# A change to a kernel

A Trainium2 kernel in raw Bass. Each change is traced through the code before it is run; then its result is given, and at the end why.

## The inputs

From the reference program:

~~~python
D_MODEL = 1024
BATCH = 1
SEQ = 512
DEPTH = 1
GRID_W = 64
NA_HEADS = 8
NA_HEAD_DIM = 64
NA_WIDTH = NA_HEADS * NA_HEAD_DIM
NA_WIN_ROWS = 8
NA_WIN_COLS = 16
DIFF_HEADS = 4
DIFF_HEAD_DIM = 64
DIFF_V_DIM = 2 * DIFF_HEAD_DIM
DIFF_QK = DIFF_HEADS * 2 * DIFF_HEAD_DIM
DIFF_WIDTH = DIFF_HEADS * DIFF_V_DIM
MIX_WIDTH = NA_WIDTH + DIFF_WIDTH
IN_WIDTH = 3 * NA_WIDTH + 2 * DIFF_QK + DIFF_WIDTH
IN_SPLITS = (NA_WIDTH, 2 * NA_WIDTH, 3 * NA_WIDTH, 3 * NA_WIDTH + DIFF_QK, 3 * NA_WIDTH + 2 * DIFF_QK)
ATTN_BLOCK = 128
T5_BUCKETS = 32
T5_MAX_DIST = 128
PEER_HEADS = 8
PEER_NKEYS = 128
PEER_N = PEER_NKEYS * PEER_NKEYS
PEER_DKEY = 256
PEER_TOPK = 16
PEER_CHUNK = 128
LN_EPS = 1e-5
DN_ALPHA = (2.0 * DEPTH) ** 0.25
DN_BETA = (8.0 * DEPTH) ** -0.25
NEG_BIG = -1e30
kernel_name = "hybrid_natten_diffattn_peer_encoder"
_drawn_inputs = setup_inputs
def setup_inputs(seed: int = 0) -> dict:
    key = jax.random.key(seed)
    ks = jax.random.split(key, 24)
    nrm = jax.random.normal
    f32 = jnp.float32
    d = D_MODEL
    return {
        "x": nrm(ks[0], (BATCH, SEQ, d), f32),
        "c": nrm(ks[1], (BATCH, d), f32),
        "w_ada": nrm(ks[2], (DEPTH, d, 6 * d), f32) * (0.2 * d ** -0.5),
        "b_ada": nrm(ks[3], (DEPTH, 6 * d), f32) * 0.01,
        "w_in": nrm(ks[4], (DEPTH, d, IN_WIDTH), f32) * d ** -0.5,
        "w_out": nrm(ks[5], (DEPTH, MIX_WIDTH, d), f32) * (MIX_WIDTH ** -0.5 * DN_BETA),
        "na_rpb": nrm(ks[6], (DEPTH, NA_HEADS, 2 * NA_WIN_ROWS - 1, 2 * NA_WIN_COLS - 1), f32) * 0.1,
        "t5_bias": nrm(ks[7], (T5_BUCKETS, DIFF_HEADS), f32) * 0.1,
        "lambda_q1": nrm(ks[8], (DEPTH, DIFF_HEAD_DIM), f32) * 0.1,
        "lambda_k1": nrm(ks[9], (DEPTH, DIFF_HEAD_DIM), f32) * 0.1,
        "lambda_q2": nrm(ks[10], (DEPTH, DIFF_HEAD_DIM), f32) * 0.1,
        "lambda_k2": nrm(ks[11], (DEPTH, DIFF_HEAD_DIM), f32) * 0.1,
        "diff_subln": 1.0 + 0.02 * nrm(ks[12], (DEPTH, DIFF_V_DIM), f32),
        "ln1_g": 1.0 + 0.02 * nrm(ks[13], (DEPTH, d), f32),
        "ln1_b": 0.02 * nrm(ks[14], (DEPTH, d), f32),
        "w_query": nrm(ks[15], (DEPTH, d, PEER_HEADS * PEER_DKEY), f32) * d ** -0.5,
        "sub_keys": nrm(ks[16], (DEPTH, 2, PEER_NKEYS, PEER_DKEY // 2), f32) * (PEER_DKEY // 2) ** -0.5,
        "expert_down": nrm(ks[17], (DEPTH, PEER_N, d), f32) * d ** -0.5,
        "expert_up": nrm(ks[18], (DEPTH, PEER_N, d), f32) * DN_BETA,
        "ln2_g": 1.0 + 0.02 * nrm(ks[19], (DEPTH, d), f32),
        "ln2_b": 0.02 * nrm(ks[20], (DEPTH, d), f32),
    }
def setup_inputs(seed=0):
    import zlib
    import numpy as np
    out = dict(_drawn_inputs(seed))
    spreads = {}
    factors = {'na_rpb': 2.71,
     'lambda_k1': 4.971,
     'lambda_q2': 5.427,
     'diff_subln': 2.797,
     'ln2_g': 2.835,
     'ln2_b': 2.949}
    for name, (base, spread) in spreads.items():
        noise = np.random.default_rng([zlib.crc32(name.encode()), seed]).standard_normal(out[name].shape)
        drawn = base * np.exp(spread * noise) if base else spread * noise
        out[name] = __import__('jax').numpy.asarray(drawn.astype(out[name].dtype))
    for name, factor in factors.items():
        out[name] = (out[name] * factor).astype(out[name].dtype)
    return out
~~~

## The kernel

This version passes the check below. Parts that the changes do not touch are left out, as marked.

~~~python
import math
from contextlib import ExitStack
import numpy as np
import concourse.bass as bass
from concourse import mybir
F32 = mybir.dt.float32
U32 = mybir.dt.uint32
ALU = mybir.AluOpType
ACT = mybir.ActivationFunctionType
AX_X = mybir.AxisListType.X
P = 128
D = 1024
SEQ = 512
TILES = SEQ // P
KB = D // P
HALF = 512
GRID_W = 64
GRID_H = SEQ // GRID_W
NA_HEADS, DH = 8, 64
WIN_ROWS, WIN_COLS = 8, 16
RPB_R, RPB_C = 2 * WIN_ROWS - 1, 2 * WIN_COLS - 1
DIFF_HEADS = 4
T5_BUCKETS, T5_MAX_DIST = 32, 128
PEER_HEADS, NKEYS, TOPK = 8, 128, 16
LN_EPS = 1e-5
ALPHA = 2.0 ** 0.25
LAMBDA_INIT = 0.8 - 0.6 * math.exp(-0.0)
NEG_BIG = -1e30
REMOVED = -3.4e38
T5_SPAN = SEQ + 3 * (P // 8)
T5_COPIES = P // GRID_H
COLS = P // GRID_H
OCTET = 8 * GRID_H
NEAR = [[0, 1, 2, 3], [2, 3, 4, 1], [4, 5, 6, 3], [4, 5, 6, 7]]
WINDOW = 4 * OCTET
NA_ROW = NA_HEADS * RPB_R * 8
BANKS, ATT_BANKS = 6, 8
WSLOTS = 5
HEADS = TILES * PEER_HEADS
SETS = HEADS * TOPK
ADA_CHUNKS, IN_CHUNKS = 12, 6
ADA_FIRST = 4
IN_ORDER = [2, 5, 3, 4, 0, 1]
STREAM = [("ada", i) for i in range(ADA_FIRST)]
for _i in range(IN_CHUNKS):
    STREAM += [("proj", IN_ORDER[_i])] + [("ada", i) for i in range(ADA_FIRST + 2 * _i, min(ADA_FIRST + 2 * _i + 2, ADA_CHUNKS))]
CHUNKS = len(STREAM)
HEAD_ORDER = [0, 1, 8, 2, 3, 9, 4, 5, 10, 6, 7, 11]
ATT = [(t, h) for t in range(TILES) for h in HEAD_ORDER]
STREAM_LOADS = [len(range(i, CHUNKS, WSLOTS)) for i in range(WSLOTS)]
NA_SLOT = 0
T5_SLOT = 3
OUT_SLOT = [2, 4]
QUERY_SLOT = [1, 0] + OUT_SLOT
PLACES = 8
QUARTER = 4
UP_LAG = QUARTER + 3
FIRST_UP = 14
def maps_of(a):
    return 1 if ATT[a][1] < NA_HEADS else 2
NA_TABLE = [0, 1, 1, 0]
NA_LOAD = [0, 1, 1, 2]
def key_blocks(a):
    return WINDOW // P if ATT[a][1] < NA_HEADS else SEQ // P
def octet_runs(t):
    near = NEAR[t]
    return [(near[0], 4, 0)] if t in (0, TILES - 1) else [(near[0], 3, 0), (near[3], 1, 3)]
FIRST_TILE = {16: [("mix_t", (0, 0)), ("mix_t", (0, 1)), ("out", (0, 0))], 17: [("out", (0, 1))],
              25: [("u_first", (0,)), ("u_first", (1,))],
              26: [("query", (0, 0, 0, 1))], 27: [("query", (0, 1, 0, 1))], 28: [("query", (0, 2, 0, 1))],
              29: [("query", (0, 3, 0, 1))], 30: [("key_scores", (0, 0))]}
LN_FIRST = {18: (0,), 19: (1,), 20: (2, 3, 4), 21: (5,), 22: (6, 7)}
CHOOSE_FIRST = {32 + i: (i // 8, 2 * (i % 8)) for i in range(16)}
def phase_a_groups():
    g = [("cols", ()), ("rpb_cols", ())]
    g += [("na_table", (j,)) for j in range(4)]
    g += [("h_act" if k % 3 == 1 else "h_dve", (k,)) for k in range(KB)]
    for n, (kind, i) in enumerate(STREAM[ADA_FIRST:]):
        g += [(kind, (n + ADA_FIRST, i, b)) for b in range(4 if kind == "proj" else 1)]
        if n == 0:
            g += [("t5_line", (s,)) for s in range(2)]
            g += [("keys_t", ())]
    for a in range(len(ATT) + 3):
        if a < len(ATT):
            g += [("scores", (a, m)) for m in range(maps_of(a))]
        if 2 <= a < len(ATT) + 2:
            g += [("probs_t", (a - 2,))]
        if a >= 3:
            g += [("values", (a - 3,))]
        g += FIRST_TILE.get(a, [])
    g += [("mix_t", (1, s)) for s in range(2)] + [("out", (1, 0))]
    g += [("u_t", (0, s)) for s in range(2)]
    g += [("query", (1, b, 0, 1)) for b in range(4)] + [("key_scores", (1, 0))]
    return g
HEAD_AT = [(t, h) for pair in range(2) for half in range(2) for t in (2 * pair, 2 * pair + 1)
           for h in range(4 * half, 4 * half + 4)]
POS_OF = {th: p for p, th in enumerate(HEAD_AT)}
FIRST_GROUPS = phase_a_groups()
SCHEDULE = [(0, 1, [("out", (1, 1))]), (14, 1, [("mix_t", (2, s)) for s in range(2)]),
            (22, 4, [("u_t", (1, s)) for s in range(2)]),
            (24, 4, [("query", (0, b, 1, 1)) for b in range(4)]), (34, 1, [("key_scores", (0, 1))]),
            (35, 4, [("query", (1, b, 1, 1)) for b in range(4)]), (45, 1, [("key_scores", (1, 1))]),
            (46, 2, [("out", (2, s)) for s in range(2)]),
            (56, 1, [("mix_t", (3, 0))]), (59, 1, [("mix_t", (3, 1))]), (62, 1, [("out", (3, s)) for s in range(2)]),
            (80, 2, [("query", (2, b, 0, 2)) for b in range(4)]), (98, 1, [("key_scores", (2, t)) for t in range(2)]),
            (100, 1, [("query", (3, b, 0, 2)) for b in range(4)]), (133, 1, [("key_scores", (3, t)) for t in range(2)]),
            (172, 1, [("u_t", (t, s)) for t in (2, 3) for s in range(2)]),
            (178, 1, [("query", (0, b, 2, 2)) for b in range(4)]), (212, 1, [("key_scores", (0, t)) for t in (2, 3)]),
            (214, 1, [("query", (1, b, 2, 2)) for b in range(4)]), (248, 1, [("key_scores", (1, t)) for t in (2, 3)]),
            (250, 1, [("query", (2, b, 2, 2)) for b in range(4)]),
            (284, 1, [("key_scores", (2, 2))]), (324, 1, [("key_scores", (2, 3))]),
            (326, 1, [("query", (3, b, 2, 2)) for b in range(4)]), (360, 1, [("key_scores", (3, t)) for t in (2, 3)])]
EVAC_AFTER = 3
LN_FROM = {1: 21, 2: 88, 3: 168}
ADD_AT = {8: (1, 0), 20: (1, 1), 60: (2, 0), 65: (2, 1), 81: (3, 0), 89: (3, 1)}
RESIDUAL_AFTER = {12: 0, 16: 1, 28: 2}
WEIGHED = [max(QUARTER * (n + 1), 13) for n in range(HEADS * QUARTER - 1)]
STEPS = {}
for _first, _rate, _groups in SCHEDULE:
    _steps = [(g, k) for g in _groups for k in (range(KB) if g[0] in ("query", "out") else (None,))]
    for _n, _step in enumerate(_steps):
        STEPS.setdefault(_first + _n // _rate, []).append(_step)
def ended_at(slot):
    return [g for g, k in STEPS.get(slot, []) if k in (None, KB - 1)]
GROUPS = FIRST_GROUPS + [g for i in range(SETS) for g in ended_at(i)]
INDEX = {g: i for i, g in enumerate(GROUPS)}
ON_DVE = ("cols", "rpb_cols", "h_dve", "ada", "scores", "values", "out")
FIRST_ATTENTION = INDEX[("scores", (0, 0))]
LAST_ATTENTION = INDEX[("values", (len(ATT) - 1,))]
def query_of(c, t):
    return next(("query", (c, 3, first, n)) for first, n in ((t, 1), (t - t % 2, 2))
                if ("query", (c, 3, first, n)) in INDEX)
def bank_at(g):
    if FIRST_ATTENTION <= g <= LAST_ATTENTION:
        return (g - FIRST_ATTENTION) % ATT_BANKS
    return g % BANKS if g < len(FIRST_GROUPS) else 4 + g % 2
def before_in_bank(g):
    return next((i for i in range(g - 1, -1, -1) if bank_at(i) == bank_at(g)), None)
def gather_order():
    order, ups = [], 0
    for at in range(SETS):
        order.append(("down", at))
        for _ in range(2):
            if at >= FIRST_UP and ups <= at - UP_LAG:
                order.append(("up", ups))
                ups += 1
    order += [("up", at) for at in range(ups, SETS)]
    return order
GATHERS = gather_order()
PLACE_OF, LAST_USE, USES = {}, {}, {}
_held = [[] for _ in range(PLACES)]
for _n, _g in enumerate(GATHERS):
    _place = _n % PLACES if _n < PLACES else min(range(PLACES), key=lambda p: GATHERS.index(_held[p][-1]))
    PLACE_OF[_g] = _place
    LAST_USE[_g] = _held[_place][-1] if _held[_place] else None
    _held[_place].append(_g)
    USES[_g] = len(_held[_place])
def at_head(a, head):
    return a[:, head * TOPK:(head + 1) * TOPK]
def evacuated(g):
    on_dve = GROUPS[g][0] in ON_DVE
    return on_dve, sum((GROUPS[i][0] in ON_DVE) == on_dve for i in range(g + 1))
FIRST_PROJ = INDEX[("proj", (STREAM.index(("proj", IN_ORDER[0])), IN_ORDER[0], 0))]
LAST_PROJ = INDEX[("proj", (STREAM.index(("proj", IN_ORDER[-1])), IN_ORDER[-1], 3))]
LAST_ADA = INDEX[("ada", (STREAM.index(("ada", ADA_CHUNKS - 1)), ADA_CHUNKS - 1, 0))]
EVAC = [evacuated(g) for g in range(len(GROUPS))]
EVACS_DVE = sum(on_dve for on_dve, _ in EVAC)
EVACS_ACT = len(EVAC) - EVACS_DVE
MAPS_BEFORE = [sum(maps_of(b) for b in range(a)) for a in range(len(ATT) + 1)]
DIFFS_BEFORE = [sum(maps_of(b) == 2 for b in range(a)) for a in range(len(ATT) + 1)]
def build(nc, x, c, w_ada, b_ada, w_in, w_out, na_rpb, t5_bias, lambda_q1, lambda_k1, lambda_q2,
          lambda_k2, diff_subln, ln1_g, ln1_b, w_query, sub_keys, expert_down, expert_up,
          ln2_g, ln2_b, na_place, t5_place, out):
    ctx = ExitStack()
    with ctx:
        def sb(name, shape, dt=F32):
            return ctx.enter_context(nc.sbuf_tensor(name, shape, dt))
        def sem(name):
            return ctx.enter_context(nc.semaphore(name))
        x_sb = sb("x_sb", [P, TILES, D])
        region_q, region_w = 16 * HALF, WSLOTS * KB * HALF
        big = sb("big", [P, region_q + region_w + 2 * D + KB * SEQ + 4096])
        at = region_q + region_w
        ln_tmp = big[:, at:at + 2 * D].rearrange("p (a d) -> p a d", a=2)
        region_h = big[:, at + 2 * D:at + 2 * D + KB * SEQ]
        misc = big[:, at + 2 * D + KB * SEQ:at + 2 * D + KB * SEQ + 4096]
        region_qw = big[:, 0:region_q + region_w]
# ... lines 188 to 210 left out
        keys_nat = region_qw[:, 6144:6144 + 2 * P].rearrange("p (a k) -> p a k", a=2)
        mix_t = region_qw[:, 7168:8192].rearrange("p (k s) -> p k s", k=KB)
        diag = region_qw[:, 0:2048].rearrange("p (r m) -> p r m", r=TOPK)
        ln1_rows = region_qw[:, 2048:4096].rearrange("p (a d) -> p a d", a=2)
        u_t = region_qw[:, 4096:6144].rearrange("p (k s) -> p k s", k=KB)
        dots = region_qw[:, 6144:6656]
        gate_arg = sb("gate_arg", [P, PEER_HEADS * TILES * TOPK])
# ... lines 218 to 239 left out
        probs_t = misc[:, 3072:4096].rearrange("p (r k s) -> p r k s", r=2, k=4)
        key_scores = misc[:, 0:2048].rearrange("p (t h n) -> p t h n", t=2, h=4)
        query_t = misc[:, 2048:3072].rearrange("p (b s) -> p b s", b=4)
        scratch = misc[:, 3072:3808]
# ... lines 244 to 266 left out
        pair = [ctx.enter_context(nc.psum_tensor(f"pair{i}", [P, D], F32)) for i in range(4)]
        bank = [pair[i // 2][:, (i % 2) * HALF:(i % 2 + 1) * HALF] for i in range(ATT_BANKS)]
        u_cur = pair[3]
        def bank_of(g):
            return spare_bank if GROUPS[g] == ("h_dve", (6,)) else bank[bank_at(g)]
        mod_ps = pair[3][:, 0:2 * KB]
        spare_bank = pair[3][:, HALF:D]
        na_scr = nc.dram_tensor("na_scr", [GRID_W * 4 * NA_ROW], F32, kind="Internal")
        t5_scr = nc.dram_tensor("t5_scr", [DIFF_HEADS * T5_COPIES * D], F32, kind="Internal")
# ... lines 276 to 291 left out
        pe_group = sem("pe_group")
        act_evac = sem("act_evac")
        dve_evac = sem("dve_evac")
        ones_set = sem("ones_set")
        consts = sem("consts")
# ... lines 297 to 334 left out
        def _(sp):
# ... lines 336 to 338 left out
            def chunk_used(n):
                kind, i = STREAM[n]
                if n < ADA_FIRST:
                    sp.wait_ge(mod_summed, 1)
                elif kind == "ada":
                    sp.wait_ge(ada_summed, i + 1)
                else:
                    sp.wait_ge(pe_group, INDEX[("proj", (n, i, 3))] + 1)
            def load_chunk(n):
                kind, i = STREAM[n]
                src = (w_ada if kind == "ada" else w_in)[0, :, i * HALF:(i + 1) * HALF]
                if n >= WSLOTS:
                    chunk_used(n - WSLOTS)
                sp.dma_start(w_slot[n % WSLOTS], src.rearrange("(k p) n -> p k n", p=P))\
                  .then_inc(w_in_slot[n % WSLOTS], 16)
# ... lines 354 to 367 left out
            def load_na_bias(i, t):
                for r in range(GRID_H):
                    sp.dma_start(na_bias[r::GRID_H, i, :, :, :].rearrange("p o h s -> p (o h) s"),
                                 bass.AP(na_scr, t * COLS * 4 * NA_ROW + (GRID_H - 1 - r) * 8,
                                         [[4 * NA_ROW, COLS], [RPB_R * 8, 4 * NA_HEADS], [1, OCTET]]))\
                      .then_inc(na_bias_in[NA_LOAD[t]], 16)
# ... lines 374 to 387 left out
            for i, slot in reversed(list(enumerate(OUT_SLOT))):
                chunk_used(last_chunk[slot])
                sp.dma_start(w_slot[slot], w_out[0, :, i * HALF:(i + 1) * HALF]
                             .rearrange("(k p) n -> p k n", p=P)).then_inc(w_in_slot[slot], 16)
            sp.wait_ge(dve_evac, EVAC[INDEX[("scores", (ATT.index((0, NA_HEADS - 1)), 0))]][1])
            for i, v in enumerate((ln1_g, ln1_b)):
                sp.dma_start(ln1_first[:, i, :], v[0].partition_broadcast(P)).then_inc(ln1_in, 16)
            sp.wait_ge(u_ready, 1)
            load_na_bias(0, 3)
            sp.wait_ge(dve_evac, EVAC[INDEX[("scores", (len(ATT) - 1, maps_of(len(ATT) - 1) - 1))]][1])
            for i, v in enumerate((ln1_g, ln1_b)):
                sp.dma_start(ln1_rows[:, i, :], v[0].partition_broadcast(P)).then_inc(ln1_in, 16)
            sp.dma_start(w_slot[QUERY_SLOT[1]], w_query[0, :, HALF:D].rearrange("(k p) n -> p k n", p=P))\
              .then_inc(w_in_slot[QUERY_SLOT[1]], 16)
            def load_query(c, last_use):
                sp.wait_ge(pe_group, INDEX[last_use] + 1)
                sp.dma_start(w_slot[QUERY_SLOT[c]], w_query[0, :, c * HALF:(c + 1) * HALF]
                             .rearrange("(k p) n -> p k n", p=P)).then_inc(w_in_slot[QUERY_SLOT[c]], 16)
# ... lines 406 to 417 left out
        def _(pool):
            steps = [0]
            def link(ins):
                steps[0] += 1
                ins.then_inc(pool_step, 1)
                pool.wait_ge(pool_step, steps[0])
# ... lines 424 to 445 left out
            def wait_for_place(gather):
                before = LAST_USE[gather]
                if before is None:
                    return
                kind, at = before
                if kind == "down":
                    pool.wait_ge(dot_done, at + 1)
                else:
                    pool.wait_ge(up_done, at + 1)
            last = len(ATT) - 1
            pool.wait_ge(dve_evac, EVAC[INDEX[("values", (last,))]][1])
            pool.wait_ge(pe_group, INDEX[("values", (last,))] + 1)
            for n, gather in enumerate(GATHERS):
# ... lines 459 to 467 left out
        def _(pe):
            def product(ps, pairs):
                last = None
                for i, (a, b) in enumerate(pairs):
                    last = nc.tensor.matmul(ps, a, b, start=(i == 0), stop=(i == len(pairs) - 1))
                return last
            def mod_columns(n):
                pe.wait_ge(ada_summed, n + 1)
                for b in range(4):
                    last = nc.tensor.matmul(mod_ps[:, 4 * n + b:4 * n + b + 1], first_sum[:, n, b * P:(b + 1) * P],
                                            ones[:, 0:1], start=True, stop=True)
                return last
            pe.wait_ge(consts, 2)
            def wait_for_bank(g):
                before = before_in_bank(g)
                if before is not None and GROUPS[g] != ("h_dve", (6,)):
                    on_dve, count = EVAC[before]
                    pe.wait_ge(dve_evac if on_dve else act_evac, count)
            def query_weights(c, first, n):
                loads = 1 if c < 2 else 2
                slot = QUERY_SLOT[c]
                pe.wait_ge(w_in_slot[slot], 16 * (STREAM_LOADS[slot] + loads))
                for t in range(first, first + n):
                    src = ("u_first", (1,)) if (c, t) == (0, 0) else ("u_t", (t, 1))
                    pe.wait_ge(act_evac, EVAC[INDEX[src]][1])
            def query_part(ps, c, b, first, n, k):
                lo = (first % 2) * P
                src = u_t[:, k, lo:lo + n * P] if (c, first) != (0, 0) else qk_t[:, k + 4 * (k // 4), P:2 * P]
                return nc.tensor.matmul(ps[:, 0:n * P], w_slot[QUERY_SLOT[c]][:, k, b * P:(b + 1) * P],
                                        src, start=(k == 0), stop=(k == KB - 1))
            def u_columns(ps, t, s):
                pe.wait_ge(u_ready, t + 1)
                for i in range(4):
                    k = 4 * s + i
                    last = nc.tensor.transpose(ps[:, i * P:(i + 1) * P], u_sb[:, t, k * P:(k + 1) * P], ident[:, :])
                return last
            def mix_columns(ps, t, s):
                pe.wait_ge(mixed_ready, t + 1)
                for i in range(4):
                    k = 4 * s + i
                    last = nc.tensor.transpose(ps[:, i * P:(i + 1) * P], mixed[:, t, k * P:(k + 1) * P], ident[:, :])
                return last
            def out_part(ps, t, s, k):
                if k == 0:
                    pe.wait_ge(act_evac, EVAC[INDEX[("mix_t", (t, 1))]][1])
                    if t == 0:
                        pe.wait_ge(w_in_slot[OUT_SLOT[s]], 16 * (STREAM_LOADS[OUT_SLOT[s]] + 1))
                src = qk_t[:, k + 4 * (k // 4), 0:P] if t == 0 else mix_t[:, k, :]
                return nc.tensor.matmul(ps[:, :], src, w_slot[OUT_SLOT[s]][:, k, :], start=(k == 0), stop=(k == KB - 1))
            def key_products(ps, c, t):
                lo = (t % 2) * P
                pe.wait_ge(act_evac, EVAC[INDEX[query_of(c, t)]][1])
                for i in range(4):
                    src = query_t[:, i, lo:lo + P] if (c, t) != (0, 0) else query_first[:, i, :]
                    last = nc.tensor.matmul(ps[:, i * P:(i + 1) * P], src, keys_t[:, i % 2, :], start=True, stop=True)
                return last
            for g, (kind, args) in enumerate(FIRST_GROUPS):
                ps = bank_of(g)
                wait_for_bank(g)
# ... lines 527 to 533 left out
                elif kind == "na_table":
                    j, = args
                    if j == 0:
                        pe.wait_ge(place_in, 16)
                        pe.wait_ge(dve_evac, EVAC[INDEX[("rpb_cols", ())]][1])
                    half, heads = j // 2, slice((j % 2) * NA_ROW // 16, (j % 2 + 1) * NA_ROW // 16)
                    rows = ps[:, 0:NA_ROW // 2].rearrange("p (m e) -> p m e", e=8)
# ... lines 541 to 564 left out
                elif kind == "proj":
                    n, which, b = args
                    if g == FIRST_PROJ:
                        pe.wait_ge(act_evac, EVAC[INDEX[("h_act", (KB - 1,))]][1])
                        pe.wait_ge(dve_evac, EVAC[INDEX[("h_dve", (KB - 2,))]][1])
                    if b == 0:
                        pe.wait_ge(w_in_slot[n % WSLOTS], 16 * (n // WSLOTS + 1))
                    w = w_slot[n % WSLOTS]
                    if which % 3 == 2:
                        last = product(ps[:, :], [(h_t[:, k, b * P:(b + 1) * P], w[:, k, :]) for k in range(KB)])
                    else:
                        last = product(ps[:, :], [(w[:, k, b * P:(b + 1) * P], h_t[:, k, :]) for k in range(KB)])
                elif kind == "scores":
                    a, m = args
                    t, h = ATT[a]
                    if h < NA_HEADS:
                        part, q_at, k_at = (h % 2) * DH, h // 2, 4 + h // 2
                    else:
                        part, q_at, k_at = m * DH, 8 + h - NA_HEADS, 12 + h - NA_HEADS
                    if g == FIRST_ATTENTION:
                        pe.wait_ge(act_evac, EVAC[LAST_PROJ][1])
                    query = qk_t[part:part + DH, q_at, t * P:(t + 1) * P]
                    if h >= NA_HEADS:
                        last = product(ps[:, :], [(query, qk_t[part:part + DH, k_at, :])])
                    else:
                        for first, n, at in octet_runs(t):
                            last = nc.tensor.matmul(ps[:, at * OCTET:(at + n) * OCTET], query,
                                                    qk_t[part:part + DH, k_at, first * OCTET:(first + n) * OCTET],
                                                    start=True, stop=True)
                elif kind == "probs_t":
                    a, = args
                    if maps_of(a) == 1:
                        pe.wait_ge(exp_done, MAPS_BEFORE[a + 1])
                    else:
                        pe.wait_ge(diff_done, DIFFS_BEFORE[a + 1])
                    src = na_probs[:, a % 3, :] if maps_of(a) == 1 else diff_probs[:, 0, :]
                    for k in range(key_blocks(a)):
                        last = nc.tensor.transpose(ps[:, k * P:(k + 1) * P], src[:, k * P:(k + 1) * P], ident[:, :])
                elif kind == "values":
                    a, = args
                    t, h = ATT[a]
                    pe.wait_ge(act_evac, EVAC[INDEX[("probs_t", (a,))]][1])
                    lo, n = (h * DH, DH) if h < NA_HEADS else (HALF + (h - NA_HEADS) * P, P)
                    if h >= NA_HEADS:
                        last = product(ps[:, 0:n], [(probs_t[:, a % 2, k, :], v_sb[:, k, lo:lo + n]) for k in range(4)])
                    elif t in (0, TILES - 1):
                        last = product(ps[:, 0:n], [(probs_t[:, a % 2, k, :], v_sb[:, NEAR[t][2 * k] // 2, lo:lo + n])
                                                    for k in range(2)])
                    else:
                        if (t, h) == (1, 0):
                            pe.wait_ge(beside_ready, 4)
                        last = product(ps[:, 0:n], [(probs_t[:, a % 2, 0, :], v_sb[:, t, lo:lo + n]),
                                                    (probs_t[:, a % 2, 1, :], v_beside[:, t - 1, lo:lo + n])])
                elif kind == "mix_t":
                    last = mix_columns(ps, *args)
                elif kind == "out":
                    for k in range(KB):
                        last = out_part(ps, *args, k)
                elif kind == "u_t":
                    last = u_columns(ps, *args)
                elif kind == "u_first":
                    last = u_columns(ps, 0, *args)
                elif kind == "query":
                    c, b, first, n = args
                    if b == 0:
                        query_weights(c, first, n)
                    for k in range(KB):
                        last = query_part(ps, c, b, first, n, k)
                elif kind == "key_scores":
                    last = key_products(ps, *args)
                last.then_inc(pe_group, 1)
                if kind == "h_dve" and args[0] == 6:
                    for n in range(ADA_FIRST):
                        last = mod_columns(n)
                    last.then_inc(mod_summed, 1)
            firsts_act = sum(not EVAC[g][0] for g in range(len(FIRST_GROUPS)))
            pe.wait_ge(act_evac, firsts_act)
            pe.wait_ge(dve_evac, sum(EVAC[g][0] for g in range(len(FIRST_GROUPS))))
            for at in range(SETS):
                t, h = HEAD_AT[at // TOPK]
                j = at % TOPK
                if t >= 2 and h == 0 and j == 0:
                    pe.wait_ge(sums_read, 2 * (t - 1))
                place = PLACE_OF["up", at]
                pe.wait_ge(diag_done, at + 1)
                pe.wait_ge(place_in_use[place], 16 * USES["up", at])
                for s in range(2):
                    last = nc.tensor.matmul(pair[t % 2][:, s * HALF:(s + 1) * HALF], diag[:, j, :],
                                            places[place][:, s * HALF:(s + 1) * HALF],
                                            start=(h == 0 and j == 0), stop=(h == PEER_HEADS - 1 and j == TOPK - 1))
                last.then_inc(up_done, 1)
                for group, k in STEPS.get(at, []):
                    kind, args = group
                    g = INDEX[group]
                    if k in (None, 0):
                        wait_for_bank(g)
                    if kind == "query":
                        if (args[1], k) == (0, 0):
                            query_weights(args[0], args[2], args[3])
                        last = query_part(bank_of(g), *args, k)
                    elif kind == "out":
                        last = out_part(bank_of(g), *args, k)
                    elif kind == "mix_t":
                        last = mix_columns(bank_of(g), *args)
                    elif kind == "u_t":
                        last = u_columns(bank_of(g), *args)
                    else:
                        last = key_products(bank_of(g), *args)
                    if k in (None, KB - 1):
                        last.then_inc(pe_group, 1)
        @block.scalar
        def _(act):
            nc.scalar.dma_start(na_place_sb, na_place).then_inc(place_in, 16)
            for r in range(GRID_H):
                nc.scalar.dma_start(x_sb[r::GRID_H, :, :], x[0, r * GRID_W:(r + 1) * GRID_W, :]
                                    .rearrange("(t p) d -> p t d", p=COLS)).then_inc(x_in, 16)
            nc.scalar.dma_start(t5_place_sb, t5_place).then_inc(t5_in, 16)
            nc.scalar.dma_start(t5_lhs, t5_bias).then_inc(t5_in, 16)
            nc.scalar.dma_start(keys_nat, sub_keys[0].rearrange("a n k -> n a k")).then_inc(keys_in, 16)
            act.wait_ge(dve_evac, EVAC[INDEX[("cols", ())]][1])
            nc.scalar.activation(c_exp, c_col, ACT.Exp, scale=-1.0).then_inc(c_exp_done, 1)
            def ln_deviation(n):
                act.wait_ge(ln_var, n + 1)
                nc.scalar.activation(ln_std[:, 0:1], mean_var[:, 1:2], ACT.Sqrt, bias=eps).then_inc(ln_dev, 1)
            def gate(head):
                act.wait_ge(idx_ready, head + 1)
                if head >= 2:
                    act.wait_ge(weight_done, (head - 1) * QUARTER)
                nc.scalar.activation(gate_exps[:, head % 2, :], at_head(gate_arg, head), ACT.Exp,
                                     accum_out=gate_sum[:, head % 2:head % 2 + 1]).then_inc(gate_done, 1)
            def expert_gelu(head, q):
                lo = q * QUARTER
                act.wait_ge(dot_done, head * TOPK + lo + QUARTER)
                nc.scalar.activation(acts[:, head % 2, lo:lo + QUARTER], at_head(dots, head)[:, lo:lo + QUARTER],
                                     ACT.Gelu).then_inc(gelu_done, 1)
            def evacuate(g):
                kind, args = GROUPS[g]
                ps = bank_of(g)
                act.wait_ge(pe_group, g + 1)
                if kind == "u_first":
                    s, = args
                    dst = qk_t[:, 8 * s:8 * s + 4, P:2 * P]
                    ps = ps.rearrange("p (k s) -> p k s", k=4)
                elif kind == "mix_t":
                    t, s = args
                    if t >= 2:
                        act.wait_ge(pe_group, INDEX[("out", (t - 1, 1))] + 1)
                    dst = qk_t[:, 8 * s:8 * s + 4, 0:P] if t == 0 else mix_t[:, 4 * s:4 * s + 4, :]
                    ps = ps.rearrange("p (k s) -> p k s", k=4)
                elif kind == "u_t":
                    t, s = args
                    lo = (t % 2) * P
                    dst = u_t[:, 4 * s:4 * s + 4, lo:lo + P]
                    ps = ps.rearrange("p (k s) -> p k s", k=4)
                elif kind == "query":
                    c, b, first, n = args
                    lo = (first % 2) * P
                    dst = query_t[:, b, lo:lo + n * P] if (c, first) != (0, 0) else query_first[:, b, :]
                    ps = ps[:, 0:n * P]
                else:
                    c, t = args
                    dst = key_scores[:, t % 2, 2 * (c % 2):2 * (c % 2) + 2, :]
                    ps = ps.rearrange("p (h n) -> p h n", h=2)
                    before = [POS_OF[t, h - 4] if c >= 2 else POS_OF[t - 2, h + 4] for h in (2 * c, 2 * c + 1)
                              if c >= 2 or t >= 2]
                    if before:
                        act.wait_ge(idx_ready, max(before) + 1)
                nc.scalar.activation(dst, ps, ACT.Copy).then_inc(act_evac, 1)
            for g, (kind, args) in enumerate(FIRST_GROUPS):
                ps = bank_of(g)
                if (kind, args) == ("mix_t", (1, 1)):
                    gate(0)
                if kind in ("u_first", "mix_t", "u_t", "query", "key_scores"):
                    evacuate(g)
                    continue
                if kind == "scores":
# ... lines 741 to 745 left out
                    else:
                        raw = diff_raw[:, m, :].rearrange("p (r o e) -> p o r e", r=GRID_H, e=8)
                        exps = diff_probs[:, m, :].rearrange("p (o r e) -> p o r e", r=GRID_H, e=8)
                    act.wait_ge(dve_evac, EVAC[g][1])
                    nc.scalar.activation(exps, raw, ACT.Exp, bias=row_min[:, slot:slot + 1], scale=-1.0,
                                         accum_out=row_sum[:, slot:slot + 1]).then_inc(exp_done, 1)
# ... lines 752 to 770 left out
                if kind == "h_act":
                    k, = args
                    act.wait_ge(mod_ready, 1)
                    nc.scalar.activation(h_t[:, k, :], ps[:, :], ACT.Identity, bias=mod_cols[:, k:k + 1],
                                         scale=mod_cols[:, KB + k:KB + k + 1]).then_inc(act_evac, 1)
                    continue
                scale = 1.0
# ... lines 778 to 804 left out
                elif kind == "probs_t":
                    a, = args
                    ps = ps[:, 0:key_blocks(a) * P]
                    dst = probs_t[:, a % 2, 0:key_blocks(a), :].rearrange("p k s -> p (k s)")
                nc.scalar.activation(dst, ps, ACT.Copy, scale=scale).then_inc(act_evac, 1)
                if (kind, args) == ("na_table", (3,)):
                    act.wait_ge(act_evac, EVAC[g][1])
                    nc.scalar.dma_start(bass.AP(na_scr, 0, [[NA_ROW, P], [P * NA_ROW, 2], [1, NA_ROW]]), na_stage)\
                      .then_inc(na_written, 16)
# ... lines 814 to 819 left out
                if (kind, args) == ("t5_line", (1,)):
                    act.wait_ge(act_evac, EVAC[g][1])
                    nc.scalar.dma_start(bass.AP(t5_scr, 0, [[D, DIFF_HEADS * T5_COPIES], [1, D]]), t5_line)\
                      .then_inc(t5_written, 16)
            def diagonals(head, q):
                act.wait_ge(weight_done, head * QUARTER + q + 1)
                for j in range(q * QUARTER, (q + 1) * QUARTER):
                    at = head * TOPK + j
                    if at >= TOPK:
                        act.wait_ge(up_done, at - TOPK + 1)
                    nc.scalar.activation(diag[:, j, :], ident[:, :], ACT.Copy,
                                         scale=weights[:, head % 2, j:j + 1]).then_inc(diag_done, 1)
                    for group in ended_at(at - EVAC_AFTER):
                        if group[0] not in ON_DVE:
                            evacuate(INDEX[group])
            def deviation(t):
                act.wait_ge(var2_ready, t + 1)
                nc.scalar.activation(rstd4[:, 0:1], mean_var[:, 1:2], ACT.Sqrt, bias=eps).then_inc(sqrt_done, 1)
            deviation_before = {}
            for n, (t, at) in enumerate(LN_FROM.items()):
                deviation_before[(at + 1) // QUARTER] = 2 * n
                deviation_before[(at + 5) // QUARTER] = 2 * n + 1
            for head in range(HEADS):
                for q in range(QUARTER):
                    if head * QUARTER + q in deviation_before:
                        ln_deviation(deviation_before[head * QUARTER + q])
                    expert_gelu(head, q)
                    diagonals(head, q)
                    if q == 2 and head + 1 < HEADS:
                        gate(head + 1)
                if head in RESIDUAL_AFTER:
# ... lines 851 to 853 left out
        def _(dve):
# ... lines 855 to 857 left out
            def link(ins):
                steps[0] += 1
                ins.then_inc(dve_step, 1)
                dve.wait_ge(dve_step, steps[0])
            def statistics(src):
                for s in range(2):
                    last = v.bn_stats(stats[:, s, :], src[:, s * HALF:(s + 1) * HALF])
                link(last)
# ... lines 866 to 888 left out
            def add_mix(t, s):
                g = INDEX[("out", (t, s))]
                if s == 0 and t < 2:
                    dve.wait_ge(ln1_in, 32 * (t + 1))
                if (t, s) == (0, 0):
                    dve.wait_ge(dve_evac, EVAC[LAST_ADA][1])
                y = ln_tmp[:, 1, s * HALF:(s + 1) * HALF]
                xs = x_sb[:, t, s * HALF:(s + 1) * HALF]
                dve.wait_ge(pe_group, g + 1)
                v.tensor_tensor(y, bank_of(g), mods[:, 0, s * HALF:(s + 1) * HALF], ALU.mult).then_inc(dve_evac, 1)
                dve.wait_ge(dve_evac, EVAC[g][1])
                link(v.scalar_tensor_tensor(out=xs, in0=xs, scalar=ALPHA, in1=y, op0=ALU.mult, op1=ALU.add))
            def rsqrt_var(width):
                norms[0] += 1
                dve.wait_ge(rstd_ready, norms[0])
            def scale_heads(t):
                rsqrt_var(DIFF_HEADS)
                o4 = mixed[:, t, HALF:D].rearrange("p (h e) -> p h e", h=DIFF_HEADS)
                for i in range(DIFF_HEADS):
                    last = v.tensor_scalar(o4[:, i, :], o4[:, i, :], rstd4[:, i:i + 1], 1.0 - LAMBDA_INIT,
                                           ALU.mult, ALU.mult)
                link(last)
                v.tensor_tensor(o4, o4, subln[:, :].unsqueeze(1).to_broadcast([P, DIFF_HEADS, P]),
                                ALU.mult).then_inc(mixed_ready, 1)
            def choose(head, step):
# ... lines 914 to 924 left out
                best_j = area[:, 720:736].bitcast(U32)
                h0, h1 = key_scores[:, t % 2, h % 4, 0:NKEYS], key_scores[:, t % 2, h % 4, NKEYS:2 * NKEYS]
                lo = 0 if step < 3 else 8
                top, where = top_v[:, :, lo:lo + 8], top_i[:, :, lo:lo + 8]
                if step == 0 and head % 2 == 0:
                    dve.wait_ge(act_evac, EVAC[INDEX[("key_scores", (h // 2, t))]][1])
                if step in (0, 3):
                    v.max(top[:, 0, :], h0)
                    link(v.max(top[:, 1, :], h1))
                elif step in (1, 4):
                    v.max_index(where[:, 0, :], top[:, 0, :], h0)
# ... lines 936 to 943 left out
                elif step == 6:
                    link(v.max(best_v[:, 0:8], cand))
                elif step == 7:
                    link(v.max_index(best_j[:, 0:8], best_v[:, 0:8], cand))
                elif step == 8:
                    link(v.match_replace(cand, best_v[:, 0:8], cand, REMOVED))
                elif step == 9:
                    link(v.max(best_v[:, 8:16], cand))
                elif step == 10:
                    link(v.max_index(best_j[:, 8:16], best_v[:, 8:16], cand))
# ... lines 954 to 975 left out
            dve.wait_ge(pe_group, g + 1)
            v.tensor_copy(cols[:, :], bank_of(g)[:, 0:3 * KB]).then_inc(dve_evac, 1)
            g = INDEX[("rpb_cols", ())]
            dve.wait_ge(ones_set, 1)
            dve.wait_ge(pe_group, g + 1)
            v.tensor_copy(rpb_t[0:RPB_C, :], bank_of(g)[0:RPB_C, 0:NA_HEADS * RPB_R]).then_inc(dve_evac, 1)
            dve.wait_ge(c_exp_done, 1)
            link(v.tensor_scalar_add(c_exp, c_exp, 1.0))
            link(v.reciprocal(c_exp, c_exp))
            link(v.tensor_tensor(c_exp, c_exp, c_col, ALU.mult))
            def sum_chunk(n):
                at = STREAM.index(("ada", n))
                dve.wait_ge(w_in_slot[at % WSLOTS], 16 * (at // WSLOTS + 1))
                if n >= ADA_FIRST + 2:
                    dve.wait_ge(dve_evac, EVAC[INDEX[("ada", (STREAM.index(("ada", n - 2)), n - 2, 0))]][1])
                acc = first_sum[:, n, :] if n < ADA_FIRST else ada_sum[:, n % 2, :]
                w = w_slot[at % WSLOTS]
# ... lines 993 to 1010 left out
            dve.wait_ge(consts, 2)
            for g, (kind, args) in enumerate(FIRST_GROUPS):
                ps = bank_of(g)
                if kind == "ada":
# ... lines 1015 to 1022 left out
                    v.scalar_tensor_tensor(out=dst, in0=ps[:, :], scalar=0.0 if part == 3 else 1.0, in1=dst,
                                           op0=ALU.add, op1=ALU.add).then_inc(dve_evac, 1)
                elif kind == "h_dve":
                    k, = args
                    dve.wait_ge(pe_group, g + 1)
                    v.tensor_scalar(h_t[:, k, :], ps[:, :], mod_cols[:, KB + k:KB + k + 1], mod_cols[:, k:k + 1],
                                    ALU.mult, ALU.add).then_inc(dve_evac, 1)
                    if k == KB - 2:
                        dve.wait_ge(rows_in, 80)
# ... lines 1032 to 1039 left out
                elif kind == "scores":
# ... lines 1041 to 1059 left out
                    v.tensor_tensor_reduce(out=dst, in0=scored, in1=bias, scale=1.0,
                                           scalar=3.0e38, op0=ALU.add, op1=ALU.min,
                                           accum_out=row_min[:, slot:slot + 1]).then_inc(dve_evac, 1)
                elif kind == "values":
                    a, = args
                    t, h = ATT[a]
                    dve.wait_ge(pe_group, g + 1)
                    if h < NA_HEADS:
                        slot = (a % 3) * 2
                        v.tensor_scalar(mixed[:, t, h * DH:(h + 1) * DH], ps[:, 0:DH], row_inv[:, slot:slot + 1],
                                        None, ALU.mult).then_inc(dve_evac, 1)
                    else:
                        lo = HALF + (h - NA_HEADS) * P
                        slot = (a % 3) * 2
                        v.tensor_scalar(mixed[:, t, lo:lo + P], ps[:, 0:P], row_inv[:, slot:slot + 1],
                                        None, ALU.mult).then_inc(dve_evac, 1)
                    if h == NA_HEADS + DIFF_HEADS - 1:
                        dve.wait_ge(dve_evac, EVAC[g][1])
                        o = mixed[:, t, HALF:D]
                        sq = ln_tmp[:, 0, 0:HALF]
                        link(v.tensor_tensor(sq, o, o, ALU.mult))
                        link(v.tensor_reduce(var4, sq.rearrange("p (h e) -> p h e", h=DIFF_HEADS), AX_X, ALU.add))
                        v.tensor_scalar_mul(var4, var4, 1.0 / P).then_inc(var_ready, 1)
                    if a == len(ATT) - 1:
                        scale_heads(t)
                    elif h == HEAD_ORDER[0] and t > 0:
                        scale_heads(t - 1)
                if kind == "scores" and args[1] == maps_of(args[0]) - 1 and args[0] >= 1:
                    finish_maps(v, dve, link, dve_evac, args[0] - 1, row_inv, row_sum, exp_done, neg_lambda, ratio, diff_probs, diff_done)
                if kind == "probs_t" and args[0] == len(ATT) - 2:
                    finish_maps(v, dve, link, dve_evac, len(ATT) - 1, row_inv, row_sum, exp_done, neg_lambda, ratio, diff_probs, diff_done)
                if kind == "out" and args[0] == 0:
                    add_mix(*args)
# ... lines 1093 to 1099 left out
            def weigh(head, q):
                k, lo = head % 2, q * QUARTER
                if q == 0:
                    dve.wait_ge(gate_done, head + 1)
                    link(v.reciprocal(gate_sum[:, k:k + 1], gate_sum[:, k:k + 1]))
                    if head >= 2:
                        dve.wait_ge(diag_done, (head - 1) * TOPK)
                dve.wait_ge(gelu_done, head * QUARTER + q + 1)
                v.scalar_tensor_tensor(out=weights[:, k, lo:lo + QUARTER], in0=gate_exps[:, k, lo:lo + QUARTER],
                                       scalar=gate_sum[:, k:k + 1], in1=acts[:, k, lo:lo + QUARTER],
                                       op0=ALU.mult, op1=ALU.mult).then_inc(weight_done, 1)
            def residual(t):
# ... lines 1112 to 1125 left out
            def finish(t):
                dve.wait_ge(sqrt_done, t + 1)
                link(v.reciprocal(rstd4[:, 1:2], rstd4[:, 0:1]))
                link(v.scalar_tensor_tensor(out=sums, in0=sums, scalar=mean_var[:, 0:1], in1=ln2_rows[:, 0, :],
                                            op0=ALU.subtract, op1=ALU.mult))
                if t > 0:
                    dve.wait_ge(stored, 16 * GRID_H * t)
                v.scalar_tensor_tensor(out=ln_tmp[:, 1, :], in0=sums, scalar=rstd4[:, 1:2], in1=ln2_rows[:, 1, :],
                                       op0=ALU.mult, op1=ALU.add).then_inc(y_ready, 1)
            for head in range(HEADS):
                t, h = HEAD_AT[head]
                if h % 4 == 0:
# ... lines 1138 to 1141 left out
                for j in range(TOPK):
# ... lines 1143 to 1145 left out
                    v.tensor_tensor_reduce(out=places[place], in0=places[place], in1=u_cur[:, :], scale=1.0,
                                           scalar=0.0, op0=ALU.mult, op1=ALU.add,
                                           accum_out=dots[:, at:at + 1]).then_inc(dot_done, 1)
                    for n in range(WEIGHED.count(at)):
                        first = WEIGHED.index(at) + n
                        weigh(first // QUARTER, first % QUARTER)
                    if 0 < head < HEADS - 1 and j < TOPK // 2:
                        choose(head + 1, 2 * j)
                        choose(head + 1, 2 * j + 1)
# ... lines 1155 to 1163 left out
                if head - 1 in RESIDUAL_AFTER:
                    finish(RESIDUAL_AFTER[head - 1])
            weigh(HEADS - 1, QUARTER - 1)
            residual(TILES - 1)
            finish(TILES - 1)
def finish_maps(v, dve, link, dve_evac, a, row_inv, row_sum, exp_done, neg_lambda, ratio, diff_probs, diff_done):
    lo = (a % 3) * 2
    n = maps_of(a)
    if a >= 3:
        dve.wait_ge(dve_evac, EVAC[INDEX[("values", (a - 3,))]][1])
    dve.wait_ge(exp_done, MAPS_BEFORE[a + 1])
    link(v.reciprocal(row_inv[:, lo:lo + n], row_sum[:, lo:lo + n]))
    if n == 2:
        link(v.scalar_tensor_tensor(out=ratio[:, lo:lo + 1], in0=row_inv[:, lo + 1:lo + 2], scalar=neg_lambda,
                                    in1=row_sum[:, lo:lo + 1], op0=ALU.mult, op1=ALU.mult))
        v.scalar_tensor_tensor(out=diff_probs[:, 0, :], in0=diff_probs[:, 1, :], scalar=ratio[:, lo:lo + 1],
                               in1=diff_probs[:, 0, :], op0=ALU.mult, op1=ALU.add).then_inc(diff_done, 1)
def na_placement():
    col = np.arange(GRID_W)
    start = np.clip(col - WIN_COLS // 2, 0, GRID_W - WIN_COLS)
    valid = (col[None] >= start[:, None]) & (col[None] < start[:, None] + WIN_COLS)
    off = np.clip(col[None] - col[:, None], -(WIN_COLS - 1), WIN_COLS - 1) + WIN_COLS - 1
    place = np.zeros((T5_BUCKETS, GRID_W, GRID_W), np.float32)
    for o in range(RPB_C):
        place[o] = (off == o) & valid
    place[RPB_C] = np.where(valid, 0.0, NEG_BIG)
    near = np.array([NEAR[i // COLS] for i in range(GRID_W)])
    place = place.reshape(T5_BUCKETS, GRID_W, 8, 8)[:, col[:, None], near, :]
    return np.ascontiguousarray(place.transpose(0, 3, 1, 2).reshape(T5_BUCKETS, 8 * 4 * GRID_W))
def t5_placement():
    rel = np.arange(D) - (SEQ - 1)
    half = T5_BUCKETS // 2
    exact = half // 2
    n = np.abs(rel)
    far = np.maximum(n, 1).astype(np.float32)
    large = exact + (np.log(far / np.float32(exact)) / np.float32(math.log(T5_MAX_DIST / exact))
                     * np.float32(half - exact)).astype(np.int32)
    bucket = np.where(rel > 0, half, 0) + np.where(n < exact, n, np.minimum(large, half - 1))
    return (bucket[None] == np.arange(T5_BUCKETS)[:, None]).astype(np.float32)
_INS = ["x", "c", "w_ada", "b_ada", "w_in", "w_out", "na_rpb", "t5_bias", "lambda_q1", "lambda_k1",
        "lambda_q2", "lambda_k2", "diff_subln", "ln1_g", "ln1_b", "w_query", "sub_keys", "expert_down",
        "expert_up", "ln2_g", "ln2_b"]
def kernel(**inputs):
# ... lines 1207 to 1213 left out
    for name, a in given.items():
        arrays[f"in_{name}"] = a
        args.append(nc.dram_tensor(f"in_{name}", a.shape, mybir.dt.from_np(a.dtype), kind="ExternalInput").ap())
    args.append(nc.dram_tensor("out_x", (1, SEQ, D), F32, kind="ExternalOutput").ap())
# ... lines 1218 to 1221 left out
~~~

## The check

Each version is built for the chip and then run in the instruction-level simulator with its race detector on. The run must end, and the outputs must be finite and agree with the reference within bounds. A version can fail by a data race, a semaphore race, a deadlock, NaN or inf, wrong values, a read of memory that it has not written, or a refusal by the build. The simulator fills memory that was never written with NaN and refuses most reads of bytes that still belong to an earlier tile. The race detector takes semaphore waits and drains, with what follows from them, as order. Queue order serves between TensorE's matmuls and transposes, except in the row-tile case below; on another engine it does not order a compute instruction's write after an earlier compute instruction's read, whatever the distance. It also counts as data races, when nothing orders them, two engines on one PSUM bank and 32-partition quadrant, reads included; two matmuls from different row tiles of one tiling mode into one bank and quadrant; and two Pool instructions in which different Q7 cores both read or both write the same 16 partitions, the cores being counted from each operand's start partition. A wait on an engine's compute instruction covers its earlier compute instructions. Most reads of SBUF or PSUM bytes last written under another tensor's name are refused, padding included.

## Change 1, to the kernel above

~~~diff
--- before.py
+++ after.py
@@ -55,7 +55,7 @@
 PLACES = 8
 QUARTER = 4
 UP_LAG = QUARTER + 3
-FIRST_UP = 14
+FIRST_UP = UP_LAG
 def maps_of(a):
     return 1 if ATT[a][1] < NA_HEADS else 2
 NA_TABLE = [0, 1, 1, 0]
@@ -88,15 +88,15 @@
         if a >= 3:
             g += [("values", (a - 3,))]
         g += FIRST_TILE.get(a, [])
-    g += [("mix_t", (1, s)) for s in range(2)] + [("out", (1, 0))]
-    g += [("u_t", (0, s)) for s in range(2)]
-    g += [("query", (1, b, 0, 1)) for b in range(4)] + [("key_scores", (1, 0))]
+    g += [("mix_t", (1, s)) for s in range(2)] + [("u_t", (0, s)) for s in range(2)]
+    g += [("query", (1, b, 0, 1)) for b in range(2)] + [("out", (1, 0))]
     return g
 HEAD_AT = [(t, h) for pair in range(2) for half in range(2) for t in (2 * pair, 2 * pair + 1)
            for h in range(4 * half, 4 * half + 4)]
 POS_OF = {th: p for p, th in enumerate(HEAD_AT)}
 FIRST_GROUPS = phase_a_groups()
-SCHEDULE = [(0, 1, [("out", (1, 1))]), (14, 1, [("mix_t", (2, s)) for s in range(2)]),
+SCHEDULE = [(0, 8, [("query", (1, b, 0, 1)) for b in (2, 3)]), (5, 1, [("key_scores", (1, 0))]),
+            (4, 1, [("out", (1, 1))]), (14, 1, [("mix_t", (2, s)) for s in range(2)]),
             (22, 4, [("u_t", (1, s)) for s in range(2)]),
             (24, 4, [("query", (0, b, 1, 1)) for b in range(4)]), (34, 1, [("key_scores", (0, 1))]),
             (35, 4, [("query", (1, b, 1, 1)) for b in range(4)]), (45, 1, [("key_scores", (1, 1))]),
@@ -114,7 +114,7 @@
 LN_FROM = {1: 21, 2: 88, 3: 168}
 ADD_AT = {8: (1, 0), 20: (1, 1), 60: (2, 0), 65: (2, 1), 81: (3, 0), 89: (3, 1)}
 RESIDUAL_AFTER = {12: 0, 16: 1, 28: 2}
-WEIGHED = [max(QUARTER * (n + 1), 13) for n in range(HEADS * QUARTER - 1)]
+WEIGHED = [QUARTER * (n + 1) for n in range(HEADS * QUARTER - 1)]
 STEPS = {}
 for _first, _rate, _groups in SCHEDULE:
     _steps = [(g, k) for g in _groups for k in (range(KB) if g[0] in ("query", "out") else (None,))]
~~~

### Trace

1. The hunks in order.
 - `FIRST_UP` goes from 14 to `UP_LAG` = 7, which alters `GATHERS`, `PLACE_OF`, `LAST_USE` and `USES`.
 - The tail of `FIRST_GROUPS` becomes mix_t(1,·), u_t(0,·), query(1,0..1) and then out(1,0). This moves banks `g % BANKS` and the `EVAC` counts.
 - `SCHEDULE` gains query(1,2..3) at rate 8 from slot 0 and key_scores(1,0) at slot 5; out(1,1) moves to slots 4 to 11.
 - `WEIGHED` loses its floor of 13, so it reads 4, 8, 12, and so on.

2. Gathers. At down 7, `ups <= at - UP_LAG` gives 0 <= 0, so up 0 follows down 7. The order is down 0..7, up 0, down 8, up 1, down 9. Places go round n % 8. Up 0 takes place 0 and waits `dot_done` 1; down 8 takes place 1 and waits `dot_done` 2; up 3 follows down 6. Up 4 (n = 16) waits `up_done` 1, while down 12 (n = 17) waits `dot_done` 9. Could Pool stall before down 8? Its waits up to there need only dots 0 and 1, so DVE can reach slot 8.

3. Late groups. Let N = len(FIRST_GROUPS). The first entry's 16 steps at rate 8 put all eight k of query(1,2) in slot 0 and all of query(1,3) in slot 1. `ended_at(0)` is therefore query(1,2), index N; query(1,3) is N+1, key_scores(1,0) is N+2 and out(1,1) is N+3. The last two sit in different banks, since 4 + g % 2 alternates. Out(1,1) starts in slot 4 and waits through `before_in_bank` for query(1,3), evacuated by ACT after diagonal 4. PE's slot 4 itself needs `diag_done` 5, so that order is consistent. key_scores(1,0) in slot 5 waits the evacuation of query(1,3) too. The `pe_group` order matches `GROUPS`.

4. PE's entry into the expert loop. Before slot 0 it runs `pe.wait_ge(dve_evac, sum(EVAC[g][0] for g in range(len(FIRST_GROUPS))))`. "out" is in `ON_DVE`, and out(1,0) is still in `FIRST_GROUPS`, as its last member. The count therefore includes the evacuation of out(1,0). Who supplies it? In DVE's first loop the line is `if kind == "out" and args[0] == 0: add_mix(*args)`, which skips t = 1. `ADD_AT` names (1, 0) at slot 8. So PE cannot issue up product 0 or query(1,2) until DVE performs add_mix(1,0) at slot 8.

5. ACT in head 0. The order is `expert_gelu(0, 0)` (needs `dot_done` 4), `diagonals(0, 0)`, `expert_gelu(0, 1)`. DVE weighs quarter 0 at slot 4 after gelu 0; that completes, given gate(0) issued at mix_t(1,1). Diagonals 0 to 3 follow with no `up_done` wait, as at < TOPK. At at = 3, `ended_at(at - EVAC_AFTER)` = `ended_at(0)` = query(1,2), which is not on DVE, so `evacuate` runs `act.wait_ge(pe_group, g + 1)`, value N+1. Before the change slots 0 to 7 held only out(1,1), an `ON_DVE` group, so ACT had no such wait here. Now ACT stops at diagonal 3 until PE ends slot 0.

6. DVE at slot 8. `WEIGHED[1]` = 8, so after the dot product it calls weigh(0, 1), whose `dve.wait_ge(gelu_done, head * QUARTER + q + 1)` asks for 2. Gelu 2 is `expert_gelu(0, 1)`, behind ACT's wait of step 5. Does add_mix(1,0) come before weigh within slot 8? The lookup of `ADD_AT` is in lines left out. Three lines stand between `for j in range(TOPK):` and the reduction, which still needs `at`, `place` and normally the gather wait defined there; printed lines then give weigh and choose, and the larger omitted block follows choose. The add therefore appears to come after weigh. Even the numbers of the old code suit this: weigh did not start until slot 13, so the add at 8 was free.

7. Closing the cycle. DVE at slot 8 waits `gelu_done` 2; ACT waits `pe_group` N+1; PE waits the `dve_evac` of out(1,0); DVE issues that add only after the weigh it is stuck on. Each queue issues in order, so nothing slips past.

8. Remaining places, briefly. The key_scores(1,0) evacuation has an empty `before` list for c = 1, t = 0, and choose reads those scores for head 2 only, during head 1. Later up places wait `up_done` of up k-4, which is consistent. No race shows before the stop.

9. Weighing. The cycle in step 7 is met in head 0 on every schedule, provided the add follows weigh in slot 8, which the printed layout strongly supports but does not print. The expected result is a run in which DVE, ACT and PE wait on each other for ever.

Verdict before the run: it deadlocks (chance of passing: 7 in 100).

### Result

The version deadlocked.

~~~text
DeadlockException: Deadlock detected!
simulate(): machine quiescent with 18 timeline(s) still parked — deadlock:
  core 0 I-10949: parked on SemWait { wait: SyncWait { sync_type: semaphore, id: 161, ant_name: Some("gelu_done"), wait_mode: sem_ge_imm, wait_value: Some(2), wait_reg: None }, receive_overhead_ns: 7 }
  core 0 I-144: parked on SemWait { wait: SyncWait { sync_type: semaphore, id: 120, ant_name: Some("pe_group"), wait_mode: sem_ge_imm, wait_value: Some(250), wait_reg: None }, receive_overhead_ns: 0 }
  core 0 I-291: parked on SemWait { wait: SyncWait { sync_type: semaphore, id: 164, ant_name: Some("up_done"), wait_mode: sem_ge_imm, wait_value: Some(1), wait_reg: None }, receive_overhead_ns: 8 }
  core 0 I-5450: parked on SemWait { wait: SyncWait { sync_type: semaphore, id: 122, ant_name: Some("dve_evac"), wait_mode: sem_ge_imm, wait_value: Some(130), wait_reg: None }, receive_overhead_ns: 12 }
  core 0 I-8404: parked on SemWait { wait: SyncWait { sync_type: semaphore, id: 120, ant_name: Some("pe_group"), wait_mode: sem_ge_imm, wait_value: Some(228), wait_reg: None }, receive_overhead_ns: 8 }
[cut]
~~~

## Trying a fix

Steps 4 to 7 found it: DVE stands at `gelu_done` 2, ACT at `pe_group` 228 (query(1,2), index 227), PE at `dve_evac` 130 (out(1,0)). Removing `WEIGHED`'s floor set it off. The add must precede slot 8's weigh; its `ADD_AT` key supplies that.

~~~diff
--- before.py
+++ after.py
@@ -113,5 +113,5 @@
 EVAC_AFTER = 3
 LN_FROM = {1: 21, 2: 88, 3: 168}
-ADD_AT = {8: (1, 0), 20: (1, 1), 60: (2, 0), 65: (2, 1), 81: (3, 0), 89: (3, 1)}
+ADD_AT = {7: (1, 0), 20: (1, 1), 60: (2, 0), 65: (2, 1), 81: (3, 0), 89: (3, 1)}
 RESIDUAL_AFTER = {12: 0, 16: 1, 28: 2}
 WEIGHED = [QUARTER * (n + 1) for n in range(HEADS * QUARTER - 1)]
~~~

Slot 7 has no weigh and its down gather waits for no place, so DVE reaches the add with only gelu 1. PE then ends slot 0, ACT passes diagonal 3, and gelu 2 follows. The count stays 130, and out(1,1) stays 131. Query(1,3) and key_scores(1,0) are ended before their evacuations. The risk is an alias or wait in left-out lines that the stop hid; the printed order shows none. Chance of passing: 86 in 100.

The patched version passed the check.

The pass confirms that the add in slot 7 opens the cycle, not every hidden order; the patched version was not run on a chip. The patch cures the fault and gives up no hunk, though PE still holds up product 0 until that add. "The add must precede slot 8's weigh" is too strong: out(1,0) has bank 4, which no up product writes, so PE's entry count could omit it, leaving it to `wait_for_bank`. "Removing `WEIGHED`'s floor set it off" names only half: the cycle also needs query(1,2) in slot 0, whose evacuation ACT awaits before gelu 2.

## Why change 1 failed

Each engine issues in order, so an unmet wait also holds back the later instruction that another engine needs. That comes from the code and the message. The passing kernel was protected because weigh started at slot 13, after the add at 8, and slots 0 to 7 held no group that ACT evacuates. A chip would hang too, unsatisfiable waits being what the Trainium skill's debugging-hangs page lists as a cause.

The trace in hindsight. The trace's forecast was right, by the true cause. Steps 4 to 7 decided it. Step 6 rested on left-out lines for weigh preceding the add in slot 8; the parked `gelu_done` wait, with the add's `dve_evac` count unmet, settles that doubt, and the patched version passed with the add one slot earlier.

Step 8 is false in "choose reads those scores for head 2 only": key_scores(1,0) fills rows 2 and 3, so heads 2 and 3 read them, the latter during head 2. Its "up k-4" also holds only through up 504: once the downs run out, ups 505 to 511 wait for a late dot or for an up more than four back. Neither slip has a bearing on the outcome.

To carry over. When a change pulls a consumer such as weigh to an earlier slot and puts ACT-evacuated groups into the first slots, walk the cycle of in-order waits from any bulk wait that counts an evacuation the other engine performs later.
